# A change to a kernel

A Trainium2 kernel in Tile for eight cores. Each change is traced through the code before it is run; then its result is given, and at the end why.

## The inputs

From the reference program:

~~~python
D_MODEL = 2048
BATCH = 1
SEQ = 512
DEPTH = 1
SGU_WIDTH = D_MODEL // 2
SGU_CHUNK = 128
SGU_GROUPS = 8
SGU_GROUP_DIM = SGU_WIDTH // SGU_GROUPS
HY_WIDTH = D_MODEL // 2
HY_ORDER = 2
HY_SHORT = 3
HY_EMB = 33
HY_BANDS = (HY_EMB - 1) // 2
HY_FILTER_HIDDEN = 64
HY_DIRS = 2
HY_DECAY_TARGET = 1e-2
HY_FAST_DECAY = 0.3
HY_SLOW_DECAY = 1.5
HY_FILTER_INIT_SCALE = 0.05
N_BRANCHES = 2
D_FF = 4 * D_MODEL
IN_WIDTH = 2 * SGU_WIDTH + (HY_ORDER + 1) * HY_WIDTH + N_BRANCHES * D_MODEL
N_MOD = 6
DEEPNORM_ALPHA = (2.0 * DEPTH) ** 0.25
DEEPNORM_BETA = (8.0 * DEPTH) ** -0.25
LN_EPS = 1e-5
kernel_name = "hybrid_gmlp_hyena_deepnorm_adaln_block"
~~~

The reference program's inputs, by name, type and shape, before any split over the cores:

~~~text
x: bfloat16 [1, 512, 2048]
c: bfloat16 [1, 2048]
w_ada: bfloat16 [1, 2048, 12288]
b_ada: bfloat16 [1, 12288]
w_in: bfloat16 [1, 2048, 9216]
b_in: bfloat16 [1, 9216]
sgu_ln_g: bfloat16 [1, 1024]
sgu_ln_b: bfloat16 [1, 1024]
sgu_w: bfloat16 [1, 8, 128, 128]
sgu_b: bfloat16 [1, 8, 128]
hy_conv_w: bfloat16 [1, 3, 3072]
hy_conv_b: bfloat16 [1, 3072]
hy_w1: bfloat16 [1, 33, 64]
hy_b1: bfloat16 [1, 64]
hy_w2: bfloat16 [1, 64, 64]
hy_b2: bfloat16 [1, 64]
hy_freq: bfloat16 [1, 64]
hy_w3: bfloat16 [1, 64, 4096]
hy_skip: bfloat16 [1, 2, 1024]
w_branch_a: bfloat16 [1, 1024, 2048]
w_branch_b: bfloat16 [1, 1024, 2048]
w_o: bfloat16 [1, 2048, 2048]
b_o: bfloat16 [1, 2048]
ln1_g: bfloat16 [1, 2048]
ln1_b: bfloat16 [1, 2048]
w_m1: bfloat16 [1, 2048, 8192]
b_m1: bfloat16 [1, 8192]
w_m2: bfloat16 [1, 8192, 2048]
b_m2: bfloat16 [1, 2048]
ln2_g: bfloat16 [1, 2048]
ln2_b: bfloat16 [1, 2048]
~~~

## The kernel

This version passes the check below. Parts that the changes do not touch are left out, as marked.

~~~python
import math
import ml_dtypes
import numpy as np
import concourse.bass as bass
import concourse.tile as tile
from concourse import mybir
BF = mybir.dt.bfloat16
F32 = mybir.dt.float32
ACT = mybir.ActivationFunctionType
ALU = mybir.AluOpType
AX = mybir.AxisListType
GROUPS = [list(range(8))]
AXES = ("core_a", "core_b", "hbm")
L = 512
ALPHA = 2.0 ** 0.25
EPS = 1e-5
MAGIC = 1.5 * 2.0 ** 23
def input_shard_spec():
    return {
        "x": (None, None, AXES),
        "c": (None, AXES),
        "w_ada": (None, AXES, None),
# ... lines 23 to 38 left out
def _split3(a):
    a = a.astype(np.float32)
    hi = a.astype(ml_dtypes.bfloat16)
    r = a - hi.astype(np.float32)
    mid = r.astype(ml_dtypes.bfloat16)
    lo = (r - mid.astype(np.float32)).astype(ml_dtypes.bfloat16)
    return hi, mid, lo
def _tiles(m):
    return np.ascontiguousarray(m.reshape(4, 128, m.shape[1]).transpose(1, 0, 2))
# ... lines 48 to 53 left out
    dft = np.stack([_tiles(np.cos(half)), _tiles(np.sin(half))], 1).astype(bf)
# ... lines 55 to 63 left out
    eye = np.eye(128, dtype=np.float32)
    return dict(dft=dft, kdft=kdft, feats=np.ascontiguousarray(feats), win=win, eye=eye.astype(bf))
def kernel(tc, ins, outs):
    nc = tc.nc
    class Ordered:
        def __init__(self, eng, names):
            self.eng, self.names = eng, names
        def __getattr__(self, n):
            f = getattr(self.eng, n)
            if n not in self.names:
                return f
            return lambda *a, **k: tc.keep_in_program_order(f(*a, **k))
# ... lines 76 to 79 left out
    K = {n: nc.inline_tensor(a, name="const_" + n) for n, a in _constants().items()}
    I = {n: a for n, a in ins.items()}
    out = outs[0]
    pid = nc.sync.partition_id()
    dma = Ordered(nc.sync, ("dma_start",)).dma_start
    with tc.sbuf_pool(name="sb", bufs=1) as sb, tc.psum_pool(name="ps", bufs=1) as pp:
        def T(shape, dt=F32, name=None, tag=None):
            return sb.tile(list(shape), dt, name=name, tag=tag or name)
        def acc(name):
            return pp.tile([128, 512], F32, name=name, tag="acc", bufs=3)
        def ch(name):
            return pp.tile([128, 512], F32, name=name, tag="ch", bufs=3)
        turn = [0]
        def any_acc(name):
            turn[0] += 1
            return (acc, ch)[turn[0] % 2](name)
        def sm(name, shape=(128, 512), dt=F32):
            return pp.tile(list(shape), dt, name=name, tag="sm", bufs=2)
        def block(outs_, n, name):
            return tc.collective(replica_groups=GROUPS, shared_outs=outs_, sems=n, stream=name)
        def send(cc, i, dst, src, sync, pat):
            inc = cc.remote_dma_broadcast_einops(dst, src, remote_sem=cc.sems[i], repeat=pat)
            tc.keep_in_program_order(cc.last_trigger)
            cc.wait_inc(cc.sems[i], inc, acquire=[sync])
        def xchg(dst, src, pat, name):
            with block([dst], 1, name) as cc:
                send(cc, 0, dst, src, cc.shared_outs[0], pat)
        crow = T([2, 128], BF, "crow")
        s.dma_start(out=crow[:], in_=I["c"][0, :].rearrange("(a b) -> a b", b=128))
# ... lines 109 to 112 left out
        eye = T([128, 128], BF, "eye")
        dma(out=eye[:], in_=K["eye"][:, :])
# ... lines 115 to 119 left out
        rowsb = T([15, 128], BF, "rowsb")
# ... lines 121 to 123 left out
        dma(out=feats[:], in_=K["feats"][:, :, :])
        w1 = T([33, 64], BF, "w1")
        dma(out=w1[:], in_=I["hy_w1"][0])
# ... lines 127 to 129 left out
        dma(out=w2r[:], in_=I["hy_w2"][0])
        wina = T([128, 16 * 1152], BF, "wina", tag="RB")
        win = wina[:, 0:16 * 640].rearrange("p (k g c) -> p k g c", k=16, c=128)
        wgt = wina[:, 16 * 640:16 * 1152].rearrange("p (g k c) -> p g k c", g=2, c=256)
# ... lines 134 to 136 left out
        KS = [2 * r + j for j in range(2) for r in range(8)]
        def load_win(k):
            dma(out=win[:, k], in_=w5[k * 128:(k + 1) * 128, :, bass.ds(pid * 128, 128)])
# ... lines 140 to 142 left out
        dma(out=w3[:], in_=I["hy_w3"][0].rearrange("h (g c) -> h g c", c=1024)[:, :, bass.ds(pid * 128, 128)])
        wind = T([128, 4, 128], BF, "wind", tag="a2")
        dma(out=wind[:], in_=K["win"][:, :].rearrange("(n p) c -> p n c", p=128)[:, :, bass.ds(pid * 128, 128)])
        skr = T([1, 2, 128], BF, "skr")
        dma(out=skr[:], in_=I["hy_skip"][:, :, :])
        ct = T([128, 16384], BF, "ct")
        xall = ct[:, 0:8192].rearrange("p (r j f) -> p r j f", r=8, j=2)
        wo = ct[:, 8192:12288].rearrange("p (k c) -> p k c", c=256)
        gt = ct[:, 12288:14336].rearrange("p (n a c) -> p n a c", n=4, c=128)
        spec = ct[:, 14336:16384].rearrange("p (k i o c) -> p k i o c", k=4, i=2, o=2)
        et = T([128, 16384], BF, "et")
        kdft = et[:, 0:4096].rearrange("p (i n f) -> p i n f", i=2, n=4)
        dft = et[:, 4096:8192].rearrange("p (i n f) -> p i n f", i=2, n=4)
        yall = [et[:, 0:4096].rearrange("p (r f) -> p r f", r=8), et[:, 8192:12288].rearrange("p (r f) -> p r f", r=8)]
# ... lines 157 to 168 left out
        mods = T([128, 96], F32, "mods")
        def modpart(lo, hi, wsl, nm, mid=(-1, None)):
            n = hi - lo
            pm = sm("pm" + nm)
            for q in range(n):
                if q == mid[0]:
                    mid[1]()
                for j in range(2):
                    pe.matmul(pm[:, q:q + 1], wsl(j, q), csil[:, j:j + 1], start=(j == 0), stop=(j == 1))
            part = T([128, n], F32, "mpart" + nm)
            v.tensor_copy(part[:], pm[:, 0:n])
            return part
        def modsum(al, lo, hi):
            v.tensor_reduce(mods[:, lo:hi], al.rearrange("p r f -> p f r"), AX.X, ALU.add)
            v.tensor_tensor(mods[:, lo:hi], mods[:, lo:hi], badc[:, lo:hi], ALU.add)
        pb = sm("pb", (128, 96), BF)
        badc = T([128, 96], F32, "badc")
        def bias():
            pe.transpose(pb[:], badar[:], eye[0:96, 0:96])
            v.tensor_copy(badc[:], pb[:])
# ... lines 189 to 213 left out
        sgw = T([128, 128], BF, "sgw")
        small.append(lambda: dma(out=sgw[:], in_=I["sgu_w"][0, 0]))
        lbrb = T([1, 128], BF, "lbrb")
        small.append(lambda: dma(out=lbrb[:], in_=I["sgu_ln_b"][:, :]))
        sbrb = T([1, 128], BF, "sbrb")
# ... lines 219 to 223 left out
        dma(out=kdft, in_=K["kdft"][:, :, :, :])
        dma(out=dft, in_=K["dft"][:, :, :, :])
# ... lines 226 to 232 left out
        lrow = T([32, 128], BF, "lrow")
        dma(out=lrow[0:16, :], in_=I["ln1_g"][0, :].rearrange("(a b) -> a b", b=128))
        dma(out=lrow[16:32, :], in_=I["ln1_b"][0, :].rearrange("(a b) -> a b", b=128))
        dma(out=wba, in_=I["w_branch_a"][0].rearrange("(k p) c -> p k c", p=128))
        dma(out=wbb, in_=I["w_branch_b"][0].rearrange("(k p) c -> p k c", p=128))
        rt = T([128, 16384], BF, "rt")
        wada2 = rt[:].rearrange("p (b j c) -> p b j c", b=4, j=2)
        wm1 = rt[:].rearrange("p (b k c) -> p b k c", b=4, k=16)
        l2r = T([128, 3, 256], BF, "l2r")
        def load_late():
            for i in range(4):
                dma(out=wada2[:, i], in_=wav[:, :, 4096 + i * 2048:6144 + i * 2048])
            for j, n in enumerate(("ln2_g", "ln2_b", "b_m2")):
                dma(out=l2r[:, j, :], in_=I[n][:, :].to_broadcast([128, 256]))
# ... lines 247 to 253 left out
        def sin_layer(p_in, b, nm):
            y = T([64, 512], F32, "sy" + nm, tag=f"q{b}")
            v.tensor_scalar(y[:], p_in, fb[:, 2:3], fb[:, b:b + 1], ALU.mult, ALU.add)
            n = T([64, 512], F32, "sn" + nm, tag="q2")
            v.tensor_scalar(n[:], y[:], MAGIC, MAGIC, ALU.add, ALU.subtract)
            v.tensor_tensor(y[:], y[:], n[:], ALU.subtract)
            return y
# ... lines 261 to 271 left out
        xf = xall.rearrange("p r j f -> p (r j) f")
        def modulate(i):
            k = KS[i]
            v.tensor_scalar(xf[:, k, :], xf[:, k, :], sc1p[:, k:k + 1], mods[:, k:k + 1], ALU.mult, ALU.add)
        ones = T([128, 128], BF, "ones")
        v.memset(ones[:], 1.0)
        onesf = T([1, 128], F32, "onesf")
        v.memset(onesf[:], 1.0)
        pacc = {g: (ch if g > 1 else acc)(f"pin{g}") for g in range(5)}
        def inproj(i):
            k = KS[i]
            for g in (2, 3, 4, 0):
                pe.matmul(pacc[g][:], win[:, k, g, :], xf[:, k, :], start=(i == 0), stop=(i == 15))
            for n in range(4):
                pe.matmul(pacc[1][:, n * 128:(n + 1) * 128], xf[:, k, n * 128:(n + 1) * 128], win[:, k, 1, :],
                          start=(i == 0 and n == 0), stop=False, skip_group_check=True)
        for i in range(3):
            modulate(i)
        p2 = sm("p2")
        pe.matmul(p2[0:64, :], w2[:], h1[:], start=True, stop=True)
        y2 = sin_layer(p2[0:64, :], 1, "2")
        h2f = T([64, 512], BF, "h2f", tag="a4")
        s.activation(h2f[:], y2[:], ACT.Sin, scale=6.283185)
        for i in range(3, 8):
            modulate(i)
        w3p = T([64, 2, 2, 128], BF, "w3p", tag="a3")
        for i in range(6):
            inproj(i)
        v.tensor_tensor(w3p[:, 0], w3[:, 0:2], w3[:, 2:4], ALU.add)
        v.tensor_tensor(w3p[:, 1], w3[:, 0:2], w3[:, 2:4], ALU.subtract)
        def filt(n):
            p = sm(f"pg{n}")
            pe.matmul(p[:], h2f[:, n * 128:(n + 1) * 128], w3p[:].rearrange("h a b c -> h (a b c)"), start=True, stop=True)
            v.tensor_tensor(gt[:, n], p[:].rearrange("p (a c) -> p a c", c=128),
                            wind[:, n, :].unsqueeze(1).to_broadcast([128, 4, 128]), ALU.mult)
            if n == 0:
                v.scalar_tensor_tensor(gt[0:1, 0, 0:2, :], skr[:], 1.0 / 512.0, gt[0:1, 0, 0:2, :], ALU.mult, ALU.add)
        for i in range(6, 16):
            if i >= 8:
                modulate(i)
            inproj(i)
            if i in (8, 9, 10, 11):
                filt(i - 8)
            if i == 13:
                cola = T([128, 21], F32, "cola")
                pra = sm("pra", (128, 21), BF)
                pe.transpose(pra[:], rowsa[:], eye[0:21, 0:21])
                v.tensor_copy(cola[:], pra[:])
        for n in range(4):
            pe.matmul(pacc[1][:, n * 128:(n + 1) * 128], ones[0:1, :], vbr[:], start=False, stop=(n == 3), skip_group_check=True)
        zc = T([128, 3, 512], BF, "zc", tag="SZ")
        zps = [T([128, 514], F32, f"zp{g}", tag=f"z{g}") for g in range(3)]
        c0s = [T([128, 512], F32, f"cv{g}", tag=f"q{g}") for g in range(3)]
# ... lines 325 to 327 left out
        def conv_a(g):
            s.activation(zps[g][:, 1:513], pacc[2 + g][:], ACT.Identity, bias=cola[:, 2 + g:3 + g])
            s.activation(c0s[g][:], zps[g][:, 0:512], ACT.Identity, bias=cola[:, 18 + g:19 + g], scale=cola[:, 9 + g:10 + g])
        def conv_v(g):
            zp, c0 = zps[g], c0s[g]
            v.scalar_tensor_tensor(c0[:], zp[:, 1:513], cola[:, 12 + g:13 + g], c0[:], ALU.mult, ALU.add)
            v.scalar_tensor_tensor(zc[:, g, :], zp[:, 2:514], cola[:, 15 + g:16 + g], c0[:], ALU.mult, ALU.add)
        def spectrum(kt):
            p = sm(f"psp{kt}")
            for ri in range(2):
                for n in range(4):
                    pe.matmul(p[:, ri * 256:(ri + 1) * 256], kdft[:, ri, n, kt * 128:(kt + 1) * 128],
                              gt[:, n, 2 * ri:2 * ri + 2, :].rearrange("p a c -> p (a c)"), start=(n == 0), stop=(n == 3))
            s.copy(spec[:, kt].rearrange("p a b c -> p (a b c)"), p[:])
        ut = T([128, 4, 128], BF, "ut0", tag="b0")
        x1t = T([128, 4, 128], BF, "x1t", tag="b1")
        def tok_major(src, dst):
            p = sm(f"pzt{src}", (128, 512), BF)
            for n in range(4):
                pe.transpose(p[:, n * 128:(n + 1) * 128], zc[:, src, n * 128:(n + 1) * 128], eye[:])
            v.tensor_copy(dst[:].rearrange("p n c -> p (n c)"), p[:])
# ... lines 349 to 358 left out
        uT = T([128, 512], BF, "uT", tag="a0")
        vg = T([128, 4, 128], F32, "vg", tag="q5")
        vst = T([128, 8], F32, "vst")
        vsq = T([128, 128], F32, "vsq")
        for n in range(4):
            s.activation(vg[:, n, :], pacc[1][:, n * 128:(n + 1) * 128], ACT.Gelu, accum_out=vst[:, n:n + 1])
        s.activation(uT[:], pacc[0][:], ACT.Gelu, bias=cola[:, 0:1])
        for n in range(4):
            s.activation(vsq[:], vg[:, n, :], ACT.Square, accum_out=vst[:, 4 + n:5 + n])
        vsa = T([128, 8, 8], F32, "vsa")
        xchg(vsa[:], vst[:], "R p f -> S p R f", "vs")
        yfs = [T([128, 4, 128], BF, f"yf{i}", tag=("b3", "a1")[i]) for i in range(2)]
        def forward(o, u):
            pf = [ch(f"pf{o}{i}") for i in range(2)]
            for i in range(2):
                for kt in range(4):
                    for n in range(4):
                        pe.matmul(pf[i][:, kt * 128:(kt + 1) * 128], dft[:, i, n, kt * 128:(kt + 1) * 128], u[:, n, :],
                                  start=(n == 0), stop=(n == 3))
            return pf
        def product(o, pf):
            uc = pf[0][:].rearrange("p (k c) -> p k c", c=128)
            us = pf[1][:].rearrange("p (k c) -> p k c", c=128)
            kr = spec[:, :, 0, o, :]
            ki = spec[:, :, 1, o, :]
            tmp = [T([128, 4, 128], F32, f"ct{i}", tag=f"q{i}") for i in range(4)]
            v.tensor_tensor(tmp[0][:], uc, kr, ALU.mult)
            v.tensor_tensor(tmp[3][:], uc, ki, ALU.mult)
            v.tensor_tensor(tmp[1][:], us, ki, ALU.mult)
            v.tensor_tensor(yfs[0][:], tmp[0][:], tmp[1][:], ALU.add)
            v.tensor_tensor(tmp[2][:], us, kr, ALU.mult)
            v.tensor_tensor(yfs[1][:], tmp[2][:], tmp[3][:], ALU.subtract)
        gates = [[T([128, 512], BF, f"gate{g}{j}") for j in range(2)] for g in range(2)]
        pgt = {}
        def gate(g, j, k0, k1):
            if k0 == 0:
                pgt[g, j] = acc(f"pgt{g}{j}")
            p = pgt[g, j]
            for k in range(k0, k1):
                pe.matmul(p[:], wgt[:, g, k, j * 128:(j + 1) * 128], xf[:, k, :], start=(k == 0), stop=(k == 15))
            if k1 == 16:
                s.activation(gates[g][j][:], p[:], ACT.Sigmoid, bias=cola[:, 5 + 2 * g + j:6 + 2 * g + j])
        pf = forward(0, ut)
        conv_v(2)
        tok_major(1, x1t)
        product(0, pf)
        v.tensor_copy(wada2[0:1, 0, 0, 0:1], vst[0:1, 0:1])
        load_late()
        gate(0, 0, 0, 16)
        pi = ch("pi0")
        for n in range(4):
            for i in range(2):
                for kt in range(4):
                    pe.matmul(pi[:, n * 128:(n + 1) * 128], dft[:, i, kt, n * 128:(n + 1) * 128], yfs[i][:, kt, :],
                              start=(i == 0 and kt == 0), stop=(i == 1 and kt == 3))
        ut1 = T([128, 4, 128], BF, "ut1", tag="b2")
        v.tensor_tensor(ut1[:].rearrange("p n c -> p (n c)"), pi[:], x1t[:].rearrange("p n c -> p (n c)"), ALU.mult)
        prw = sm("prw", (128, 16), BF)
        pe.transpose(prw[:, 0:15], rowsb[:], eye[0:15, 0:15])
        colb = T([128, 15], F32, "colb")
        v.tensor_copy(colb[:], prw[:, 0:15])
        pwt = sm("pwt", (128, 128), BF)
        pe.transpose(pwt[:], sgw[:], eye[:])
        wsT = T([128, 128], BF, "wsT")
        v.tensor_copy(wsT[:], pwt[:])
        gate(0, 1, 0, 8)
        pf = forward(1, ut1)
        product(1, pf)
        prs = sm("prs")
        pe.matmul(prs[0:1, 0:128], ones[:, 0:1], wsT[:], start=True, stop=True)
        rsr = T([1, 128], F32, "rsr", tag="vsq")
        v.tensor_copy(rsr[:], prs[0:1, 0:128])
        lbr = T([1, 128], F32, "lbr")
        v.tensor_copy(lbr[:], lbrb[:])
        gate(0, 1, 8, 16)
        prb = sm("prb")
        pe.matmul(prb[:, 0:128], lbr[:], rsr[:], start=True, stop=False)
        pe.matmul(prb[:, 0:128], ones[0:1, :], sbrb[:], start=False, stop=True)
        rb = T([128, 128], F32, "rb")
        v.tensor_copy(rb[:], prb[:, 0:128])
        vs = T([128, 8], F32, "vs")
        v.tensor_reduce(vs[:], vsa[:].rearrange("p r f -> p f r"), AX.X, ALU.add)
        v.tensor_scalar(vs[:], vs[:], 1.0 / 1024.0, None, ALU.mult)
        vm2 = T([128, 4], F32, "vm2")
        v.tensor_tensor(vm2[:], vs[:, 0:4], vs[:, 0:4], ALU.mult)
        v.tensor_tensor(vm2[:], vs[:, 4:8], vm2[:], ALU.subtract)
        vr = T([128, 4], F32, "vr")
        v.tensor_scalar(vm2[:], vm2[:], EPS, None, ALU.add)
        s.activation(vm2[:], vm2[:], ACT.Sqrt)
        v.reciprocal(vr[:], vm2[:])
        vn = T([128, 4, 128], BF, "vn", tag="a2")
        for n in range(4):
            v.tensor_scalar(vn[:, n, :], vg[:, n, :], vs[:, n:n + 1], vr[:, n:n + 1], ALU.subtract, ALU.mult)
        gate(1, 0, 0, 8)
        pi = ch("pi1")
        for i in range(2):
            for kt in range(4):
                pe.matmul(pi[:], yfs[i][:, kt, :], dft[:, i, kt, :], start=(i == 0 and kt == 0), stop=(i == 1 and kt == 3))
        pmx = sm("pmx")
        for n in range(4):
            pe.matmul(pmx[:, n * 128:(n + 1) * 128], vn[:, n, :], wsT[:], start=True, stop=True)
        mx = T([128, 4, 128], F32, "mx", tag="q4")
        v.scalar_tensor_tensor(mx[:], pmx[:].rearrange("p (n q) -> p n q", q=128), colb[:, 0:1],
                               rb[:].unsqueeze(1).to_broadcast([128, 4, 128]), ALU.mult, ALU.add)
        ya = T([128, 512], BF, "ya", tag="a3")
        v.tensor_tensor(ya[:], mx[:].rearrange("p n q -> p (n q)"), uT[:], ALU.mult)
        xchg(yall[0], ya[:], "R p f -> S p R f", "ya")
        yb = T([128, 512], BF, "yb", tag="b4")
        v.tensor_tensor(yb[:], pi[:], zc[:, 2, :], ALU.mult)
        xchg(yall[1], yb[:], "R p f -> S p R f", "yb")
        v.tensor_copy(wo[0:1, 0, 0:1], yb[0:1, 0:1])
        dma(out=wo, in_=I["w_o"][0].rearrange("(k p) c -> p k c", p=128))
        gate(1, 0, 8, 16)
        gate(1, 1, 0, 16)
        mpb = modpart(32, 80, lambda j, q: wada2[:, q // 16, j, q % 16 * 128:(q % 16 + 1) * 128], "b")
        malb = T([128, 8, 48], F32, "malb", tag="mal")
        xchg(malb[:], mpb[:], "R p f -> S p R f", "mb")
        mixall = ct[:, 0:8192].rearrange("p (h r j f) -> p h r j f", h=2, r=8, j=2)
        qall = T([128, 2, 8, 2, 258], BF, "qall", tag="RD")
        stall = T([8, 2, 2, 512], BF, "stall", tag="SZ")
        malg = T([128, 8, 16], F32, "malg")
        ta = T([128, 2, 512], F32, "ta", tag="RJ")
        m1v = I["w_m1"][0].rearrange("(k p) c -> p k c", p=128)
        m2v = I["w_m2"][0].rearrange("(r f p) c -> p f r c", r=8, f=8)
        wm2 = et[:].rearrange("p (f r c) -> p f r c", f=8, r=8)
        def load_wm1(c):
            for q in range(2):
                dma(out=wm1[:, c, 8 * q:8 * q + 8, :], in_=m1v[:, 8 * q:8 * q + 8, c * 256:(c + 1) * 256])
        load_wm1(0)
        def bra(h):
            hs = slice(h * 256, (h + 1) * 256)
            for j in range(2):
                p = acc(f"pa{h}{j}")
                for k in range(8):
                    pe.matmul(p[:, 0:256], wba[:, k, j * 128:(j + 1) * 128], yall[0][:, k, hs], start=(k == 0), stop=(k == 7))
                v.tensor_tensor(ta[:, j, hs], p[:, 0:256], gates[0][j][:, hs], ALU.mult)
        plr = sm("plr", (128, 32), BF)
        pe.transpose(plr[:], lrow[:], eye[0:32, 0:32])
        lng = T([128, 32], F32, "lng")
        v.tensor_copy(lng[:], plr[:])
        bra(0)
        pidv = nc.vector.partition_id()
        own = T([128, 4, 2], F32, "own")
        gall = T([128, 16], F32, "gall")
        ball = T([128, 16], F32, "ball")
        gown = T([128, 2], F32, "gown")
        gbo = T([128, 2], F32, "gbo")
        with block([mixall, qall[:], stall[:], malg[:]], 11, "mid") as cc:
            for h in range(2):
                hs = slice(h * 256, (h + 1) * 256)
                for j in range(2):
                    mix = T([128, 256], BF, f"mix{h}{j}", tag=f"b{2 * h + j}")
                    p = ch(f"pbh{h}{j}")
                    for k in range(8):
                        pe.matmul(p[:, 0:256], wbb[:, k, j * 128:(j + 1) * 128], yall[1][:, k, hs], start=(k == 0), stop=(k == 7))
                    tb = T([128, 256], F32, f"tb{j}", tag=("a2", "a4")[j])
                    v.tensor_tensor(tb[:], p[:, 0:256], gates[1][j][:, hs], ALU.mult)
                    v.tensor_tensor(mix[:], tb[:], ta[:, j, hs], ALU.add)
                    send(cc, 2 * h + j, mixall[:, h, :, j, :], mix[:], mixall[:, h, :, j, :], "R p f -> S p R f")
# ... lines 518 to 535 left out
            def project(h, j):
# ... lines 537 to 539 left out
                for i, k in enumerate(KS):
                    pe.matmul(p[:, 0:256], wo[:, k, j * 128:(j + 1) * 128], mixall[:, h, k // 2, k % 2, :], start=(i == 0), stop=(i == 15))
                t = T([128, 256], F32, f"tr{j}", tag=("a2", "a4")[j])
                s.activation(t[:], p[:, 0:256], ACT.Identity, bias=gbo[:, j:j + 1], scale=own[:, 0, j:j + 1])
                v.scalar_tensor_tensor(r1[:, j, hs], xto[:, j, hs], ALPHA, t[:], ALU.mult, ALU.add)
                s.activation(q[:], r1[:, j, hs], ACT.Copy, scale=gown[:, j:j + 1])
                v.tensor_copy(rbf[:, j, hs], r1[:, j, hs])
                s.activation(rsq[:, j, hs], r1[:, j, hs], ACT.Square)
                send(cc, 4 + 2 * h + j, qall[:, h, :, j, 0:256], q[:], qall[:, h, :, j, :], "R p f -> S p R f")
                if (h, j) != (1, 1):
                    c = 1 + 2 * h + j
                    v.tensor_copy(wm1[0:1, c, 0:16:8, 0:1], q[0:1, 0:2].unsqueeze(2))
                    load_wm1(c)
            def sums(h):
                hs = slice(h * 256, (h + 1) * 256)
                pst = sm(f"pst{h}")
                for i, t in ((0, rbf), (1, rsq)):
                    for j in range(2):
                        pe.matmul(pst[0:1, i * 256:(i + 1) * 256], ones[:, 0:1], t[:, j, hs], start=(j == 0), stop=(j == 1))
                st = T([1, 2, 512], BF, f"st{h}")
                v.tensor_copy(st[:, 0, :], pst[0:1, :])
                v.tensor_tensor(st[:, 1, :], pst[0:1, :], st[:, 0, :], ALU.subtract)
                send(cc, 8 + h, stall[:, h], st[:], stall[:, h], "R p a f -> S (R p) a f")
# ... lines 563 to 567 left out
            def up(h, f):
                n = 258 if h == 0 else 256
                p = any_acc(f"pm1{h}{f}")
                for i, k in enumerate(KS):
                    pe.matmul(p[:, 0:n], wm1[:, f // 2, k, f % 2 * 128:f % 2 * 128 + 128], qall[:, h, k // 2, k % 2, 0:n],
                              start=(i == 0), stop=(i == 15))
                return p
# ... lines 575 to 585 left out
        fall = [fall0[:], ct[:].rearrange("p (f r c) -> p f r c", f=8, r=8)]
        ftb = T([128, 4, 256], BF, "ftb", tag="q1")
        def stats(h):
            hs = slice(h * 256, (h + 1) * 256)
            ps = sm(f"pstb{h}")
            for i in range(2):
                pe.matmul(ps[:], ones[0:8, :], stall[:, h, i, :], start=(i == 0), stop=(i == 1))
            v.tensor_scalar(mub[:, hs], ps[:, 0:256], 1.0 / 2048.0, None, ALU.mult)
            v.tensor_tensor(var[:, hs], mub[:, hs], mub[:, hs], ALU.mult)
            v.scalar_tensor_tensor(var[:, hs], ps[:, 256:512], 1.0 / 2048.0, var[:, hs], ALU.mult, ALU.subtract)
            v.tensor_scalar(var[:, hs], var[:, hs], EPS, None, ALU.add)
            s.activation(std[:, hs], var[:, hs], ACT.Sqrt)
        def tok_scale(h):
            hs = slice(h * 256, (h + 1) * 256)
            pr2 = sm(f"pr2{h}")
            for n in range(2):
                pe.matmul(pr2[:, n:n + 1], rstd[0:1, h * 256 + n * 128:h * 256 + (n + 1) * 128], onesf[0:1, 0:1], start=True, stop=True)
            v.tensor_copy(rst2[:, 2 * h:2 * h + 2], pr2[:, 0:2])
            v.tensor_tensor(rst2[:, 2 * h:2 * h + 2], rst2[:, 2 * h:2 * h + 2], rst2[:, 2 * h:2 * h + 2], ALU.mult)
# ... lines 605 to 607 left out
        gbm2 = T([128, 256], F32, "gbm2", tag="gate01")
        x1 = T([128, 2, 512], BF, "x1", tag="q2")
        lg = T([128, 2, 2], F32, "lg")
        def g2_rows():
            for j in range(2):
                v.tensor_scalar(dg[:, j, :], eye[:], own[:, 3, j:j + 1], None, ALU.mult)
            v.tensor_copy(dgh[:, 0], dg[:])
            v.tensor_tensor(dgh[:, 1], dg[:], dgh[:, 0], ALU.subtract)
            pg2 = sm("pg2")
            for i in range(2):
                pe.matmul(pg2[:, 0:256], ones[:], dgh[:, i].rearrange("p j c -> p (j c)"), start=(i == 0), stop=(i == 1))
            v.tensor_copy(g2b[:], pg2[:, 0:256])
            v.tensor_tensor(gbm2[:], g2b[:], l2r[:, 2, :], ALU.mult)
            v.tensor_scalar(lg[:, 0, :], colb[:, 3:5], ALPHA, None, ALU.mult)
            v.tensor_scalar(lg[:, 1, :], colb[:, 5:7], ALPHA, None, ALU.mult)
        def residual(h, j):
            hs = slice(h * 256, (h + 1) * 256)
            v.tensor_tensor(r1[:, j, hs], r1[:, j, hs], mub[:, hs], ALU.subtract)
            v.tensor_tensor(r1[:, j, hs], r1[:, j, hs], rstd[:, hs], ALU.mult)
            v.tensor_scalar(x1[:, j, hs], r1[:, j, hs], lg[:, 0, j:j + 1], lg[:, 1, j:j + 1], ALU.mult, ALU.add)
        with block(fall, 16, "ffn") as cc:
            for h in range(2):
                hs = slice(h * 256, (h + 1) * 256)
                for f in range(8):
# ... lines 632 to 635 left out
                    if h == 0:
                        v.tensor_scalar(gb[:, f, 0:1], p[:, 256:257], -1.0, None, ALU.mult)
                        v.tensor_tensor(gb[:, f, 1:2], p[:, 257:258], colb[:, 7 + f:8 + f], ALU.add)
                    a = T([128, 256], F32, f"fa{f % 2}", tag=("a2", "a4")[f % 2])
                    v.scalar_tensor_tensor(a[:], mub[:, hs], gb[:, f, 0:1], p[:, 0:256], ALU.mult, ALU.add)
                    v.scalar_tensor_tensor(a[:], std[:, hs], gb[:, f, 1:2], a[:], ALU.mult, ALU.add)
                    ft = T([128, 256], BF, f"ft{f}", tag=("b4", "a3", "b0", "b1")[f])[:] if f < 4 else ftb[:, f - 4, :]
                    v.scalar_tensor_tensor(ft, a[:], 0.0, a[:], ALU.max, ALU.mult)
                    send(cc, 8 * h + f, fall[h][:, f], ft, fall[h][:, f], "R p f -> S p R f")
                    if h == 0:
                        v.tensor_copy(wm2[0:1, f, 0, 0:1], ft[0:1, 0:1])
                        dma(out=wm2[:, f], in_=m2v[:, f])
                    if f == 3:
                        v.reciprocal(rstd[:, hs], std[:, hs])
                    if f == 4:
                        tok_scale(h)
                        if h == 0:
                            g2_rows()
                    if f in (5, 6):
                        residual(h, f - 5)
        base = T([128, 4, 256], F32, "base", tag="RJ")
        oall = T([128, 4, 8, 256], BF, "oall", tag="RD")
        sall = T([128, 4, 8, 2], F32, "sall")
        with block([oall[:], sall[:]], 8, "out") as cc:
            for n in range(4):
                p = any_acc(f"pm2{n}")
                fo = fall[n // 2][:, :, :, (n % 2) * 128:(n % 2) * 128 + 128]
                for f in range(8):
                    for r in range(8):
                        pe.matmul(p[:, 0:256], fo[:, f, r, :], wm2[:, f, r, :], start=(f == 0 and r == 0), stop=(f == 7 and r == 7))
                    if n == 0 and f < 4:
                        px = sm(f"px1{f}", (128, 256), BF)
                        for j in range(2):
                            pe.transpose(px[:, j * 128:(j + 1) * 128], x1[:, j, f * 128:(f + 1) * 128], eye[:])
                        v.tensor_tensor(base[:, f, :], px[:], gbm2[:], ALU.add)
                r2 = T([128, 256], F32, f"r2_{n % 2}", tag=("gate10", "a0")[n % 2])
                s2 = T([128, 2], F32, f"s2_{n % 2}")
                r2s = T([128, 256], F32, f"r2s{n % 2}", tag=("gate11", "a1")[n % 2])
                v.scalar_tensor_tensor(r2[:], p[:, 0:256], rst2[:, n:n + 1], g2b[:], ALU.mult, ALU.mult)
                v.tensor_tensor(r2[:], r2[:], base[:, n, :], ALU.add)
                v.tensor_reduce(s2[:, 0:1], r2[:], AX.X, ALU.add)
                s.activation(r2s[:], r2[:], ACT.Square, accum_out=s2[:, 1:2])
                send(cc, n, sall[:, n], s2[:], sall[:, n], "R p f -> S p R f")
                m2 = T([128, 4], F32, f"m2_{n % 2}")
                v.tensor_reduce(m2[:, 0:2], sall[:, n].rearrange("p r f -> p f r"), AX.X, ALU.add)
                v.tensor_scalar(m2[:, 0:2], m2[:, 0:2], 1.0 / 2048.0, None, ALU.mult)
                v.tensor_tensor(m2[:, 2:3], m2[:, 0:1], m2[:, 0:1], ALU.mult)
                v.tensor_tensor(m2[:, 2:3], m2[:, 1:2], m2[:, 2:3], ALU.subtract)
                v.tensor_scalar(m2[:, 2:3], m2[:, 2:3], EPS, None, ALU.add)
                s.activation(m2[:, 2:3], m2[:, 2:3], ACT.Sqrt)
                v.reciprocal(m2[:, 3:4], m2[:, 2:3])
                v.scalar_tensor_tensor(r2[:], r2[:], m2[:, 0:1], l2r[:, 0, :], ALU.subtract, ALU.mult)
                yo = T([128, 256], BF, f"yo{n % 2}", tag=f"b{2 + n % 2}")
                v.scalar_tensor_tensor(yo[:], r2[:], m2[:, 3:4], l2r[:, 1, :], ALU.mult, ALU.add)
                send(cc, 4 + n, oall[:, n], yo[:], oall[:, n], "R p f -> S p R f")
                dma(out=out[0][n * 128:(n + 1) * 128, :], in_=oall[:, n].rearrange("p r c -> p (r c)"))
~~~

## The check

Each version is built for the chip and then run in the instruction-level simulator with its race detector on. The run must end, and the outputs must be finite and agree with the reference within bounds. A version can fail by a data race, a semaphore race, a deadlock, NaN or inf, wrong values, a read of memory that it has not written, or a refusal by the build. The simulator fills memory that was never written with NaN and refuses most reads of bytes that still belong to an earlier tile. Tile gives a tile its slot at its first write; tiles of one tag take their slots in the order in which the code first writes them, while other ready work may be reordered; a deadlock over slots is found when the kernel is built. The race detector takes semaphore waits and drains, with what follows from them, as order. Queue order serves between TensorE's matmuls and transposes, except in the row-tile case below; on another engine it does not order a compute instruction's write after an earlier compute instruction's read, whatever the distance. It also counts as data races, when nothing orders them, two engines on one PSUM bank and 32-partition quadrant, reads included; two matmuls from different row tiles of one tiling mode into one bank and quadrant; and two Pool instructions in which different Q7 cores both read or both write the same 16 partitions, the cores being counted from each operand's start partition. A wait on an engine's compute instruction covers its earlier compute instructions. Most reads of SBUF or PSUM bytes last written under another tensor's name are refused, padding included.

## Change 1, to the kernel above

~~~diff
--- before.py
+++ after.py
@@ -1,4 +1,6 @@
 import math
+from contextlib import contextmanager
+from types import SimpleNamespace
 import ml_dtypes
 import numpy as np
 import concourse.bass as bass
@@ -95,8 +97,12 @@
             return (acc, ch)[turn[0] % 2](name)
         def sm(name, shape=(128, 512), dt=F32):
             return pp.tile(list(shape), dt, name=name, tag="sm", bufs=2)
+        @contextmanager
         def block(outs_, n, name):
-            return tc.collective(replica_groups=GROUPS, shared_outs=outs_, sems=n, stream=name)
+            with tc.collective(replica_groups=GROUPS, shared_outs=outs_, sems=n, stream=name) as cc:
+                for sig in cc.barrier_signals:
+                    tc.keep_in_program_order(SimpleNamespace(ins=sig))
+                yield cc
         def send(cc, i, dst, src, sync, pat):
             inc = cc.remote_dma_broadcast_einops(dst, src, remote_sem=cc.sems[i], repeat=pat)
             tc.keep_in_program_order(cc.last_trigger)
@@ -285,17 +291,19 @@
             for n in range(4):
                 pe.matmul(pacc[1][:, n * 128:(n + 1) * 128], xf[:, k, n * 128:(n + 1) * 128], win[:, k, 1, :],
                           start=(i == 0 and n == 0), stop=False, skip_group_check=True)
-        for i in range(3):
+        for i in range(6):
             modulate(i)
+        for i in range(2):
+            inproj(i)
         p2 = sm("p2")
         pe.matmul(p2[0:64, :], w2[:], h1[:], start=True, stop=True)
         y2 = sin_layer(p2[0:64, :], 1, "2")
         h2f = T([64, 512], BF, "h2f", tag="a4")
         s.activation(h2f[:], y2[:], ACT.Sin, scale=6.283185)
-        for i in range(3, 8):
+        for i in range(6, 8):
             modulate(i)
         w3p = T([64, 2, 2, 128], BF, "w3p", tag="a3")
-        for i in range(6):
+        for i in range(2, 8):
             inproj(i)
         v.tensor_tensor(w3p[:, 0], w3[:, 0:2], w3[:, 2:4], ALU.add)
         v.tensor_tensor(w3p[:, 1], w3[:, 0:2], w3[:, 2:4], ALU.subtract)
@@ -306,12 +314,12 @@
                             wind[:, n, :].unsqueeze(1).to_broadcast([128, 4, 128]), ALU.mult)
             if n == 0:
                 v.scalar_tensor_tensor(gt[0:1, 0, 0:2, :], skr[:], 1.0 / 512.0, gt[0:1, 0, 0:2, :], ALU.mult, ALU.add)
-        for i in range(6, 16):
-            if i >= 8:
-                modulate(i)
+        for i in range(8, 16):
+            modulate(i)
+        for i in range(8, 16):
             inproj(i)
-            if i in (8, 9, 10, 11):
-                filt(i - 8)
+            if i in (9, 10, 11, 12):
+                filt(i - 9)
             if i == 13:
                 cola = T([128, 21], F32, "cola")
                 pra = sm("pra", (128, 21), BF)
@@ -366,113 +374,113 @@
         for n in range(4):
             s.activation(vsq[:], vg[:, n, :], ACT.Square, accum_out=vst[:, 4 + n:5 + n])
         vsa = T([128, 8, 8], F32, "vsa")
-        xchg(vsa[:], vst[:], "R p f -> S p R f", "vs")
-        yfs = [T([128, 4, 128], BF, f"yf{i}", tag=("b3", "a1")[i]) for i in range(2)]
-        def forward(o, u):
-            pf = [ch(f"pf{o}{i}") for i in range(2)]
+        with block([vsa[:], yall[0], yall[1]], 3, "y") as cc:
+            send(cc, 0, vsa[:], vst[:], vsa[:], "R p f -> S p R f")
+            yfs = [T([128, 4, 128], BF, f"yf{i}", tag=("b3", "a1")[i]) for i in range(2)]
+            def forward(o, u):
+                pf = [ch(f"pf{o}{i}") for i in range(2)]
+                for i in range(2):
+                    for kt in range(4):
+                        for n in range(4):
+                            pe.matmul(pf[i][:, kt * 128:(kt + 1) * 128], dft[:, i, n, kt * 128:(kt + 1) * 128], u[:, n, :],
+                                      start=(n == 0), stop=(n == 3))
+                return pf
+            def product(o, pf):
+                uc = pf[0][:].rearrange("p (k c) -> p k c", c=128)
+                us = pf[1][:].rearrange("p (k c) -> p k c", c=128)
+                kr = spec[:, :, 0, o, :]
+                ki = spec[:, :, 1, o, :]
+                tmp = [T([128, 4, 128], F32, f"ct{i}", tag=f"q{i}") for i in range(4)]
+                v.tensor_tensor(tmp[0][:], uc, kr, ALU.mult)
+                v.tensor_tensor(tmp[3][:], uc, ki, ALU.mult)
+                v.tensor_tensor(tmp[1][:], us, ki, ALU.mult)
+                v.tensor_tensor(yfs[0][:], tmp[0][:], tmp[1][:], ALU.add)
+                v.tensor_tensor(tmp[2][:], us, kr, ALU.mult)
+                v.tensor_tensor(yfs[1][:], tmp[2][:], tmp[3][:], ALU.subtract)
+            gates = [[T([128, 512], BF, f"gate{g}{j}") for j in range(2)] for g in range(2)]
+            pgt = {}
+            def gate(g, j, k0, k1):
+                if k0 == 0:
+                    pgt[g, j] = acc(f"pgt{g}{j}")
+                p = pgt[g, j]
+                for k in range(k0, k1):
+                    pe.matmul(p[:], wgt[:, g, k, j * 128:(j + 1) * 128], xf[:, k, :], start=(k == 0), stop=(k == 15))
+                if k1 == 16:
+                    s.activation(gates[g][j][:], p[:], ACT.Sigmoid, bias=cola[:, 5 + 2 * g + j:6 + 2 * g + j])
+            pf = forward(0, ut)
+            conv_v(2)
+            tok_major(1, x1t)
+            product(0, pf)
+            v.tensor_copy(wada2[0:1, 0, 0, 0:1], vst[0:1, 0:1])
+            load_late()
+            gate(0, 0, 0, 16)
+            pi = ch("pi0")
+            for n in range(4):
+                for i in range(2):
+                    for kt in range(4):
+                        pe.matmul(pi[:, n * 128:(n + 1) * 128], dft[:, i, kt, n * 128:(n + 1) * 128], yfs[i][:, kt, :],
+                                  start=(i == 0 and kt == 0), stop=(i == 1 and kt == 3))
+            ut1 = T([128, 4, 128], BF, "ut1", tag="b2")
+            v.tensor_tensor(ut1[:].rearrange("p n c -> p (n c)"), pi[:], x1t[:].rearrange("p n c -> p (n c)"), ALU.mult)
+            prw = sm("prw", (128, 16), BF)
+            pe.transpose(prw[:, 0:15], rowsb[:], eye[0:15, 0:15])
+            colb = T([128, 15], F32, "colb")
+            v.tensor_copy(colb[:], prw[:, 0:15])
+            pwt = sm("pwt", (128, 128), BF)
+            pe.transpose(pwt[:], sgw[:], eye[:])
+            wsT = T([128, 128], BF, "wsT")
+            v.tensor_copy(wsT[:], pwt[:])
+            gate(0, 1, 0, 8)
+            pf = forward(1, ut1)
+            product(1, pf)
+            prs = sm("prs")
+            pe.matmul(prs[0:1, 0:128], ones[:, 0:1], wsT[:], start=True, stop=True)
+            rsr = T([1, 128], F32, "rsr", tag="vsq")
+            v.tensor_copy(rsr[:], prs[0:1, 0:128])
+            lbr = T([1, 128], F32, "lbr")
+            v.tensor_copy(lbr[:], lbrb[:])
+            gate(0, 1, 8, 16)
+            prb = sm("prb")
+            pe.matmul(prb[:, 0:128], lbr[:], rsr[:], start=True, stop=False)
+            pe.matmul(prb[:, 0:128], ones[0:1, :], sbrb[:], start=False, stop=True)
+            rb = T([128, 128], F32, "rb")
+            v.tensor_copy(rb[:], prb[:, 0:128])
+            vs = T([128, 8], F32, "vs")
+            v.tensor_reduce(vs[:], vsa[:].rearrange("p r f -> p f r"), AX.X, ALU.add)
+            v.tensor_scalar(vs[:], vs[:], 1.0 / 1024.0, None, ALU.mult)
+            vm2 = T([128, 4], F32, "vm2")
+            v.tensor_tensor(vm2[:], vs[:, 0:4], vs[:, 0:4], ALU.mult)
+            v.tensor_tensor(vm2[:], vs[:, 4:8], vm2[:], ALU.subtract)
+            vr = T([128, 4], F32, "vr")
+            v.tensor_scalar(vm2[:], vm2[:], EPS, None, ALU.add)
+            s.activation(vm2[:], vm2[:], ACT.Sqrt)
+            v.reciprocal(vr[:], vm2[:])
+            vn = T([128, 4, 128], BF, "vn", tag="a2")
+            for n in range(4):
+                v.tensor_scalar(vn[:, n, :], vg[:, n, :], vs[:, n:n + 1], vr[:, n:n + 1], ALU.subtract, ALU.mult)
+            gate(1, 0, 0, 8)
+            pi = ch("pi1")
             for i in range(2):
                 for kt in range(4):
-                    for n in range(4):
-                        pe.matmul(pf[i][:, kt * 128:(kt + 1) * 128], dft[:, i, n, kt * 128:(kt + 1) * 128], u[:, n, :],
-                                  start=(n == 0), stop=(n == 3))
-            return pf
-        def product(o, pf):
-            uc = pf[0][:].rearrange("p (k c) -> p k c", c=128)
-            us = pf[1][:].rearrange("p (k c) -> p k c", c=128)
-            kr = spec[:, :, 0, o, :]
-            ki = spec[:, :, 1, o, :]
-            tmp = [T([128, 4, 128], F32, f"ct{i}", tag=f"q{i}") for i in range(4)]
-            v.tensor_tensor(tmp[0][:], uc, kr, ALU.mult)
-            v.tensor_tensor(tmp[3][:], uc, ki, ALU.mult)
-            v.tensor_tensor(tmp[1][:], us, ki, ALU.mult)
-            v.tensor_tensor(yfs[0][:], tmp[0][:], tmp[1][:], ALU.add)
-            v.tensor_tensor(tmp[2][:], us, kr, ALU.mult)
-            v.tensor_tensor(yfs[1][:], tmp[2][:], tmp[3][:], ALU.subtract)
-        gates = [[T([128, 512], BF, f"gate{g}{j}") for j in range(2)] for g in range(2)]
-        pgt = {}
-        def gate(g, j, k0, k1):
-            if k0 == 0:
-                pgt[g, j] = acc(f"pgt{g}{j}")
-            p = pgt[g, j]
-            for k in range(k0, k1):
-                pe.matmul(p[:], wgt[:, g, k, j * 128:(j + 1) * 128], xf[:, k, :], start=(k == 0), stop=(k == 15))
-            if k1 == 16:
-                s.activation(gates[g][j][:], p[:], ACT.Sigmoid, bias=cola[:, 5 + 2 * g + j:6 + 2 * g + j])
-        pf = forward(0, ut)
-        conv_v(2)
-        tok_major(1, x1t)
-        product(0, pf)
-        v.tensor_copy(wada2[0:1, 0, 0, 0:1], vst[0:1, 0:1])
-        load_late()
-        gate(0, 0, 0, 16)
-        pi = ch("pi0")
-        for n in range(4):
-            for i in range(2):
-                for kt in range(4):
-                    pe.matmul(pi[:, n * 128:(n + 1) * 128], dft[:, i, kt, n * 128:(n + 1) * 128], yfs[i][:, kt, :],
-                              start=(i == 0 and kt == 0), stop=(i == 1 and kt == 3))
-        ut1 = T([128, 4, 128], BF, "ut1", tag="b2")
-        v.tensor_tensor(ut1[:].rearrange("p n c -> p (n c)"), pi[:], x1t[:].rearrange("p n c -> p (n c)"), ALU.mult)
-        prw = sm("prw", (128, 16), BF)
-        pe.transpose(prw[:, 0:15], rowsb[:], eye[0:15, 0:15])
-        colb = T([128, 15], F32, "colb")
-        v.tensor_copy(colb[:], prw[:, 0:15])
-        pwt = sm("pwt", (128, 128), BF)
-        pe.transpose(pwt[:], sgw[:], eye[:])
-        wsT = T([128, 128], BF, "wsT")
-        v.tensor_copy(wsT[:], pwt[:])
-        gate(0, 1, 0, 8)
-        pf = forward(1, ut1)
-        product(1, pf)
-        prs = sm("prs")
-        pe.matmul(prs[0:1, 0:128], ones[:, 0:1], wsT[:], start=True, stop=True)
-        rsr = T([1, 128], F32, "rsr", tag="vsq")
-        v.tensor_copy(rsr[:], prs[0:1, 0:128])
-        lbr = T([1, 128], F32, "lbr")
-        v.tensor_copy(lbr[:], lbrb[:])
-        gate(0, 1, 8, 16)
-        prb = sm("prb")
-        pe.matmul(prb[:, 0:128], lbr[:], rsr[:], start=True, stop=False)
-        pe.matmul(prb[:, 0:128], ones[0:1, :], sbrb[:], start=False, stop=True)
-        rb = T([128, 128], F32, "rb")
-        v.tensor_copy(rb[:], prb[:, 0:128])
-        vs = T([128, 8], F32, "vs")
-        v.tensor_reduce(vs[:], vsa[:].rearrange("p r f -> p f r"), AX.X, ALU.add)
-        v.tensor_scalar(vs[:], vs[:], 1.0 / 1024.0, None, ALU.mult)
-        vm2 = T([128, 4], F32, "vm2")
-        v.tensor_tensor(vm2[:], vs[:, 0:4], vs[:, 0:4], ALU.mult)
-        v.tensor_tensor(vm2[:], vs[:, 4:8], vm2[:], ALU.subtract)
-        vr = T([128, 4], F32, "vr")
-        v.tensor_scalar(vm2[:], vm2[:], EPS, None, ALU.add)
-        s.activation(vm2[:], vm2[:], ACT.Sqrt)
-        v.reciprocal(vr[:], vm2[:])
-        vn = T([128, 4, 128], BF, "vn", tag="a2")
-        for n in range(4):
-            v.tensor_scalar(vn[:, n, :], vg[:, n, :], vs[:, n:n + 1], vr[:, n:n + 1], ALU.subtract, ALU.mult)
-        gate(1, 0, 0, 8)
-        pi = ch("pi1")
-        for i in range(2):
-            for kt in range(4):
-                pe.matmul(pi[:], yfs[i][:, kt, :], dft[:, i, kt, :], start=(i == 0 and kt == 0), stop=(i == 1 and kt == 3))
-        pmx = sm("pmx")
-        for n in range(4):
-            pe.matmul(pmx[:, n * 128:(n + 1) * 128], vn[:, n, :], wsT[:], start=True, stop=True)
-        mx = T([128, 4, 128], F32, "mx", tag="q4")
-        v.scalar_tensor_tensor(mx[:], pmx[:].rearrange("p (n q) -> p n q", q=128), colb[:, 0:1],
-                               rb[:].unsqueeze(1).to_broadcast([128, 4, 128]), ALU.mult, ALU.add)
-        ya = T([128, 512], BF, "ya", tag="a3")
-        v.tensor_tensor(ya[:], mx[:].rearrange("p n q -> p (n q)"), uT[:], ALU.mult)
-        xchg(yall[0], ya[:], "R p f -> S p R f", "ya")
-        yb = T([128, 512], BF, "yb", tag="b4")
-        v.tensor_tensor(yb[:], pi[:], zc[:, 2, :], ALU.mult)
-        xchg(yall[1], yb[:], "R p f -> S p R f", "yb")
-        v.tensor_copy(wo[0:1, 0, 0:1], yb[0:1, 0:1])
-        dma(out=wo, in_=I["w_o"][0].rearrange("(k p) c -> p k c", p=128))
+                    pe.matmul(pi[:], yfs[i][:, kt, :], dft[:, i, kt, :], start=(i == 0 and kt == 0), stop=(i == 1 and kt == 3))
+            pmx = sm("pmx")
+            for n in range(4):
+                pe.matmul(pmx[:, n * 128:(n + 1) * 128], vn[:, n, :], wsT[:], start=True, stop=True)
+            mx = T([128, 4, 128], F32, "mx", tag="q4")
+            v.scalar_tensor_tensor(mx[:], pmx[:].rearrange("p (n q) -> p n q", q=128), colb[:, 0:1],
+                                   rb[:].unsqueeze(1).to_broadcast([128, 4, 128]), ALU.mult, ALU.add)
+            ya = T([128, 512], BF, "ya", tag="a3")
+            v.tensor_tensor(ya[:], mx[:].rearrange("p n q -> p (n q)"), uT[:], ALU.mult)
+            send(cc, 1, yall[0], ya[:], yall[0], "R p f -> S p R f")
+            yb = T([128, 512], BF, "yb", tag="b4")
+            v.tensor_tensor(yb[:], pi[:], zc[:, 2, :], ALU.mult)
+            send(cc, 2, yall[1], yb[:], yall[1], "R p f -> S p R f")
+            v.tensor_copy(wo[0:1, 0, 0:1], yb[0:1, 0:1])
+            dma(out=wo, in_=I["w_o"][0].rearrange("(k p) c -> p k c", p=128))
         gate(1, 0, 8, 16)
         gate(1, 1, 0, 16)
         mpb = modpart(32, 80, lambda j, q: wada2[:, q // 16, j, q % 16 * 128:(q % 16 + 1) * 128], "b")
         malb = T([128, 8, 48], F32, "malb", tag="mal")
-        xchg(malb[:], mpb[:], "R p f -> S p R f", "mb")
         mixall = ct[:, 0:8192].rearrange("p (h r j f) -> p h r j f", h=2, r=8, j=2)
         qall = T([128, 2, 8, 2, 258], BF, "qall", tag="RD")
         stall = T([8, 2, 2, 512], BF, "stall", tag="SZ")
@@ -484,7 +492,6 @@
         def load_wm1(c):
             for q in range(2):
                 dma(out=wm1[:, c, 8 * q:8 * q + 8, :], in_=m1v[:, 8 * q:8 * q + 8, c * 256:(c + 1) * 256])
-        load_wm1(0)
         def bra(h):
             hs = slice(h * 256, (h + 1) * 256)
             for j in range(2):
@@ -492,18 +499,21 @@
                 for k in range(8):
                     pe.matmul(p[:, 0:256], wba[:, k, j * 128:(j + 1) * 128], yall[0][:, k, hs], start=(k == 0), stop=(k == 7))
                 v.tensor_tensor(ta[:, j, hs], p[:, 0:256], gates[0][j][:, hs], ALU.mult)
-        plr = sm("plr", (128, 32), BF)
-        pe.transpose(plr[:], lrow[:], eye[0:32, 0:32])
         lng = T([128, 32], F32, "lng")
-        v.tensor_copy(lng[:], plr[:])
-        bra(0)
         pidv = nc.vector.partition_id()
         own = T([128, 4, 2], F32, "own")
         gall = T([128, 16], F32, "gall")
         ball = T([128, 16], F32, "ball")
         gown = T([128, 2], F32, "gown")
         gbo = T([128, 2], F32, "gbo")
-        with block([mixall, qall[:], stall[:], malg[:]], 11, "mid") as cc:
+        with block([mixall, qall[:], stall[:], malg[:], malb[:]], 12, "mid") as cc:
+            send(cc, 11, malb[:], mpb[:], malb[:], "R p f -> S p R f")
+            load_wm1(0)
+            load_wm1(1)
+            plr = sm("plr", (128, 32), BF)
+            pe.transpose(plr[:], lrow[:], eye[0:32, 0:32])
+            v.tensor_copy(lng[:], plr[:])
+            bra(0)
             for h in range(2):
                 hs = slice(h * 256, (h + 1) * 256)
                 for j in range(2):
@@ -546,8 +556,8 @@
                 v.tensor_copy(rbf[:, j, hs], r1[:, j, hs])
                 s.activation(rsq[:, j, hs], r1[:, j, hs], ACT.Square)
                 send(cc, 4 + 2 * h + j, qall[:, h, :, j, 0:256], q[:], qall[:, h, :, j, :], "R p f -> S p R f")
-                if (h, j) != (1, 1):
-                    c = 1 + 2 * h + j
+                if h == 1:
+                    c = 2 + j
                     v.tensor_copy(wm1[0:1, c, 0:16:8, 0:1], q[0:1, 0:2].unsqueeze(2))
                     load_wm1(c)
             def sums(h):
@@ -608,11 +618,12 @@
         gbm2 = T([128, 256], F32, "gbm2", tag="gate01")
         x1 = T([128, 2, 512], BF, "x1", tag="q2")
         lg = T([128, 2, 2], F32, "lg")
-        def g2_rows():
+        def g2_diag():
             for j in range(2):
                 v.tensor_scalar(dg[:, j, :], eye[:], own[:, 3, j:j + 1], None, ALU.mult)
             v.tensor_copy(dgh[:, 0], dg[:])
             v.tensor_tensor(dgh[:, 1], dg[:], dgh[:, 0], ALU.subtract)
+        def g2_rows():
             pg2 = sm("pg2")
             for i in range(2):
                 pe.matmul(pg2[:, 0:256], ones[:], dgh[:, i].rearrange("p j c -> p (j c)"), start=(i == 0), stop=(i == 1))
@@ -625,7 +636,8 @@
             v.tensor_tensor(r1[:, j, hs], r1[:, j, hs], mub[:, hs], ALU.subtract)
             v.tensor_tensor(r1[:, j, hs], r1[:, j, hs], rstd[:, hs], ALU.mult)
             v.tensor_scalar(x1[:, j, hs], r1[:, j, hs], lg[:, 0, j:j + 1], lg[:, 1, j:j + 1], ALU.mult, ALU.add)
-        with block(fall, 16, "ffn") as cc:
+        sall = [T([128, 8, 2], F32, f"sall{n}") for n in range(4)]
+        with block(fall + [sall[0][:]], 17, "ffn") as cc:
             for h in range(2):
                 hs = slice(h * 256, (h + 1) * 256)
                 for f in range(8):
@@ -640,24 +652,25 @@
                     v.scalar_tensor_tensor(a[:], mub[:, hs], gb[:, f, 0:1], p[:, 0:256], ALU.mult, ALU.add)
                     v.scalar_tensor_tensor(a[:], std[:, hs], gb[:, f, 1:2], a[:], ALU.mult, ALU.add)
                     ft = T([128, 256], BF, f"ft{f}", tag=("b4", "a3", "b0", "b1")[f])[:] if f < 4 else ftb[:, f - 4, :]
-                    v.scalar_tensor_tensor(ft, a[:], 0.0, a[:], ALU.max, ALU.mult)
+                    s.activation(a[:], a[:], ACT.Relu)
+                    s.activation(ft, a[:], ACT.Square)
                     send(cc, 8 * h + f, fall[h][:, f], ft, fall[h][:, f], "R p f -> S p R f")
                     if h == 0:
                         v.tensor_copy(wm2[0:1, f, 0, 0:1], ft[0:1, 0:1])
                         dma(out=wm2[:, f], in_=m2v[:, f])
                     if f == 3:
                         v.reciprocal(rstd[:, hs], std[:, hs])
-                    if f == 4:
+                    if f == 4 and h == 0:
+                        g2_diag()
+                    if f == 6:
                         tok_scale(h)
                         if h == 0:
                             g2_rows()
                     if f in (5, 6):
                         residual(h, f - 5)
-        base = T([128, 4, 256], F32, "base", tag="RJ")
-        oall = T([128, 4, 8, 256], BF, "oall", tag="RD")
-        sall = T([128, 4, 8, 2], F32, "sall")
-        with block([oall[:], sall[:]], 8, "out") as cc:
-            for n in range(4):
+            base = T([128, 4, 256], F32, "base", tag="RJ")
+            oall = T([128, 4, 8, 256], BF, "oall", tag="RD")
+            def down(n):
                 p = any_acc(f"pm2{n}")
                 fo = fall[n // 2][:, :, :, (n % 2) * 128:(n % 2) * 128 + 128]
                 for f in range(8):
@@ -675,9 +688,10 @@
                 v.tensor_tensor(r2[:], r2[:], base[:, n, :], ALU.add)
                 v.tensor_reduce(s2[:, 0:1], r2[:], AX.X, ALU.add)
                 s.activation(r2s[:], r2[:], ACT.Square, accum_out=s2[:, 1:2])
-                send(cc, n, sall[:, n], s2[:], sall[:, n], "R p f -> S p R f")
+                return r2, s2
+            def norm(n, r2):
                 m2 = T([128, 4], F32, f"m2_{n % 2}")
-                v.tensor_reduce(m2[:, 0:2], sall[:, n].rearrange("p r f -> p f r"), AX.X, ALU.add)
+                v.tensor_reduce(m2[:, 0:2], sall[n][:].rearrange("p r f -> p f r"), AX.X, ALU.add)
                 v.tensor_scalar(m2[:, 0:2], m2[:, 0:2], 1.0 / 2048.0, None, ALU.mult)
                 v.tensor_tensor(m2[:, 2:3], m2[:, 0:1], m2[:, 0:1], ALU.mult)
                 v.tensor_tensor(m2[:, 2:3], m2[:, 1:2], m2[:, 2:3], ALU.subtract)
@@ -687,5 +701,15 @@
                 v.scalar_tensor_tensor(r2[:], r2[:], m2[:, 0:1], l2r[:, 0, :], ALU.subtract, ALU.mult)
                 yo = T([128, 256], BF, f"yo{n % 2}", tag=f"b{2 + n % 2}")
                 v.scalar_tensor_tensor(yo[:], r2[:], m2[:, 3:4], l2r[:, 1, :], ALU.mult, ALU.add)
+                return yo
+            r2, s2 = down(0)
+            send(cc, 16, sall[0][:], s2[:], sall[0][:], "R p f -> S p R f")
+            yo = norm(0, r2)
+        with block([oall[:]] + [sall[n][:] for n in range(1, 4)], 8, "out") as cc:
+            for n in range(4):
+                if n:
+                    r2, s2 = down(n)
+                    send(cc, n, sall[n][:], s2[:], sall[n][:], "R p f -> S p R f")
+                    yo = norm(n, r2)
                 send(cc, 4 + n, oall[:, n], yo[:], oall[:, n], "R p f -> S p R f")
                 dma(out=out[0][n * 128:(n + 1) * 128, :], in_=oall[:, n].rearrange("p r c -> p (r c)"))
~~~

### Trace

1. Hunks in order.
 - Imports: `contextmanager`, `SimpleNamespace`.
 - `block` becomes a generator around `tc.collective` and keeps each of `cc.barrier_signals` in program order.
 - The input projection is reordered: `modulate` 0..5, `inproj` 0..1, the `p2` chain, `modulate` 6..7, `inproj` 2..7, then all `modulate` 8..15, `inproj` 8..15, with `filt` at i = 9..12. This touches `xf`, `pacc`, tag "sm".
 - The exchanges "vs", "ya" and "yb" become one block "y" with 3 semaphores over `vsa`, `yall[0]`, `yall[1]`. Its body is re-indented.
 - The exchange of `malb` moves into "mid" as semaphore 11 of 12. `load_wm1(0)`, `load_wm1(1)`, the `plr` transpose and `bra(0)` follow it.
 - `project` loads chunks 2 and 3 of `wm1`, at h == 1 only.
 - `g2_rows` is split into `g2_diag` and `g2_rows`.
 - `sall` becomes four tiles. "ffn" gets 17 semaphores and `sall[0]`.
 - The squared ReLU moves from one Vector instruction to two ScalarE activations.
 - `g2_diag` runs at f == 4; `tok_scale` and `g2_rows` run at f == 6.
 - The output loop is split into `down` and `norm`. Part 0 starts inside "ffn", and "out" keeps 8 semaphores.

2. Generator `block`. Does each `with` still get one collective? `yield cc` stands inside the `with`, so entry and exit bracket the caller's body as before. The signals come from `cc`; how the builder treats them is not printed. In the printed order, each block's signals follow the triggers of the earlier blocks, so no printed line makes a signal precede something that it needs.

3. Projection order. Is every `xf[:, k, :]` modulated before its matmul? i = 0, 1: `modulate(0..5)` comes first. i = 6, 7: `for i in range(6, 8): modulate(i)` precedes `for i in range(2, 8): inproj(i)`. i = 15: the whole loop `range(8, 16)` of `modulate` precedes. Each i occurs once, so `start=(i == 0)` and `stop=(i == 15)` keep their places, and `pacc[1]` still gets its single start at i = 0, n = 0. That agrees with the Trainium skill's PSUM page: a second start in the same bank and quadrant would clear the bits of the other columns.

4. Tag "sm", two buffers, in this stretch: p2, pg0, pg1, pg2, pg3 (i = 9..12), pra (i = 13). Each has its Vector reader directly after its matmul or transpose, and `pra` comes after `filt(3)`. `w3p` is written before the first `filt`. No circular wait appears.

5. Block "y". Can a peer write `yall[0]` while `kdft` is still read here? Both are `et[:, 0:4096]`, and the only printed readers of `kdft` are the matmuls in `spectrum`. Its call sites lie in lines left out. `dft` is `et[:, 4096:8192]` and is not shared. Semaphores 0, 1, 2 are used once each. `vsa` is read by `v.tensor_reduce(vs[:], ...)` after `send(cc, 0, ...)` with its acquire. `wo` is `ct[:, 8192:12288]`, outside the shared ranges. Nothing printed conflicts.

6. Block "mid". Indices: `2 * h + j` gives 0..3, `4 + 2 * h + j` gives 4..7, `8 + h` gives 8 and 9, and the new one is 11. Index 10 is presumably for `malg`, in lines left out. 12 semaphores fit. `mixall` overlaps `xall`, whose last printed readers are `gate(1, 0, 8, 16)` and `gate(1, 1, 0, 16)`, both ahead of the block. `lng` is written by `v.tensor_copy(lng[:], plr[:])` ahead of the h loop.

7. `load_wm1(1)` early. `wm1[:, 1]` and `wada2[:, 1]` are the same 4096 columns of `rt`. `modpart(32, 80, ...)` reads blocks `q // 16` = 0, 1, 2 and precedes the loads in the code, so the DMA's write follows those reads as a tracked dependency on one tile. Chunks: 0 and 1 early, then `c = 2 + j` gives 2 and 3. All four are loaded once. Whether some `up` precedes chunk 2 in the code depends on lines left out.

8. Squared ReLU. `s.activation(a[:], a[:], ACT.Relu)` then `ACT.Square` into `ft` gives max(a, 0) squared, equal to the old max(a, 0) times a. Operands are in SBUF, which ScalarE reads and writes. The write-then-read of `a` on one engine gets its wait from the tile dependency.

9. Split of `g2_rows`. `g2_diag` keeps the writes of `dg`, `dgh[:, 0]` and `dgh[:, 1]`. Everything from `pg2 = sm("pg2")` on belongs to the new `g2_rows`: the matmuls, `g2b`, `gbm2`, and also `v.tensor_scalar(lg[:, 0, :], colb[:, 3:5], ALPHA, None, ALU.mult)` and `v.tensor_scalar(lg[:, 1, :], colb[:, 5:7], ALPHA, None, ALU.mult)`. These two are unchanged lines between the hunks, so they stay in `g2_rows`.

10. Who reads `lg`, and when? `residual(h, j)` ends with `v.tensor_scalar(x1[:, j, hs], r1[:, j, hs], lg[:, 0, j:j + 1], lg[:, 1, j:j + 1], ALU.mult, ALU.add)`. Loop h = 0 by hand:
 - f = 0..2: none of these conditions.
 - f = 3: `v.reciprocal(rstd[:, hs], std[:, hs])`.
 - f = 4: `g2_diag()`; `lg` untouched.
 - f = 5: `if f in (5, 6): residual(h, f - 5)` is `residual(0, 0)`. It reads `lg[:, 0, 0:1]` and `lg[:, 1, 0:1]`.
 - f = 6: `tok_scale(0)`, `g2_rows()`, which writes `lg` for the first time, then `residual(0, 1)`.
 - f = 7: nothing. For h = 1 `lg` is filled.

 Formerly `g2_rows()` ran at f = 4, one trip before the first read. Now the read comes one trip before the first write.

11. Could something else have filled `lg`? `lg = T([128, 2, 2], F32, "lg")` is created after the left-out lines 605 to 607, and its tag is its own name. From there to f = 5 the only left-out lines are 632 to 635, inside the f loop where `p` is made. The printed writers of `lg` are only the two in `g2_rows`. Could scheduling save it? No: a dependency follows code order, so the read has no earlier writer to wait for; the later write would even be ordered behind the read. The tile has no slot by a first write when it is read.

12. Remaining places. `tok_scale` at f = 6 writes `rst2`, read outside it first in `down(0)` after the loops. `dgh` is written at f = 4 and read at f = 6. "ffn" semaphores: `8 * h + f` is 0..15, and 16 for `sall[0]`, so 17 fit. "out": n = 1..3 and 4..7; index 0 is unused. `sall[1..3]` are in that block's shared outputs. `yo` of part 0 carries over into n = 0. In `down(0)`, `base[:, f, :]` for f < 4 uses `x1` from all four `residual` calls, so it would also inherit bad values.

13. Weighing. The projection reorder, the chunk loads and the merged blocks show no fault in the printed lines. The read of `lg` in `residual(0, 0)` before any write is certain on every core and every schedule. It concerns never-written bytes of a tile. Any NaN in `x1`, then `base`, then the output would only be its consequence. The forecast is a failure by a read of unwritten memory.

Verdict before the run: it reads memory that it has not written, or goes out of bounds (chance of passing: 3 in 100).

### Result

The version read memory that it had not written, or went out of bounds.

~~~text
concourse.bass_interp.WorkerFailure: Worker process crashed during simulation: 1 (exit code 1), 2 (exit code 1), 3 (exit code 1), 4 (exit code 1), 5 (exit code 1), 6 (exit code 1), 7 (exit code 1), 8 (exit code 1)
Worker 1 raised RuntimeError: Attempt to read data for sbuf tensor lg_1302 (id: 138) accessed memory that's uninitialized
(The other workers' errors are in this exception's `raised`, and on stderr.)
~~~

## Trying a fix

Steps 10 and 11 found this fault: `lg_1302` in Worker 1's message is the tile `lg`, read in `residual(0, 0)` at f = 5. Both its writes must precede that call. They need only `colb`, so `g2_diag` at f = 4 suits them.

~~~diff
--- before.py
+++ after.py
@@ -624,4 +624,6 @@
             v.tensor_copy(dgh[:, 0], dg[:])
             v.tensor_tensor(dgh[:, 1], dg[:], dgh[:, 0], ALU.subtract)
+            v.tensor_scalar(lg[:, 0, :], colb[:, 3:5], ALPHA, None, ALU.mult)
+            v.tensor_scalar(lg[:, 1, :], colb[:, 5:7], ALPHA, None, ALU.mult)
         def g2_rows():
             pg2 = sm("pg2")
@@ -630,6 +632,4 @@
             v.tensor_copy(g2b[:], pg2[:, 0:256])
             v.tensor_tensor(gbm2[:], g2b[:], l2r[:, 2, :], ALU.mult)
-            v.tensor_scalar(lg[:, 0, :], colb[:, 3:5], ALPHA, None, ALU.mult)
-            v.tensor_scalar(lg[:, 1, :], colb[:, 5:7], ALPHA, None, ALU.mult)
         def residual(h, j):
             hs = slice(h * 256, (h + 1) * 256)
~~~

`g2_diag` runs at f = 4 of h = 0, so both halves of `lg` are written before any `residual` reads them, and the reads now depend on those writes. The values are unchanged, and no tile, PSUM buffer or semaphore is added. What remains is a second fault that the crash hid: the early `down(0)`, the unused index 0 of "out", or the signal ordering in `block`. None shows one in the printed lines. Chance of passing: 85 in 100.

The patched version passed the check.

The run confirms that with `lg` filled in `g2_diag` at f = 4 the whole kernel passes the check; the patched version was not run on a chip. The patch cures the fault: the same two writes now come before their first reader. It takes back only the move of these two writes to f = 6; `tok_scale` and the rest of `g2_rows` stay there. The other hunks passed together, and none was tested alone.

## Why change 1 failed

The check's rule decides: most reads of memory that the version has not written fail, this Vector read of `lg` among them, and a dependency follows code order, so a write later in the code cannot serve an earlier read. Before the change `g2_rows` ran whole at f = 4, ahead of `residual(0, 0)`.

A chip would be harmed too (not run): by the code, `x1[:, 0, 0:256]` would be built from whatever bytes lay there and pass through `base` into `out`.

The trace in hindsight. The forecast was right, by the right cause. Step 10 decided it; step 9 supplied the fact that the `lg` lines stay in `g2_rows`, and step 11 closed off another writer. The patched version keeps the other hunks, so its pass settles, for the check only, the doubts left in steps 2, 5, 6 and 7. Step 2 rested on unprinted builder behaviour, step 5 on the unprinted call sites of `spectrum`, step 6 on a guess that index 10 serves `malg`, and step 7 on unprinted lines about `up`. The bad `x1` passing on to `base`, in step 12, is a consequence and no second fault.

To carry over. When a helper is split, or all or part of it is moved to another place in the code, list every tile that each part writes, including in unchanged lines between the hunks, and see that the write still comes before the tile's first reader, both by loop trip and within a trip.
